# A change to a kernel

A Trainium2 kernel in raw Bass. Each change is traced through the code before it is run; then its result is given, and at the end why.

## The inputs

From the reference program:

~~~python
D_MODEL = 1024
BATCH = 1
SEQ = 1024
DEPTH = 2
DEC_BATCH = 8
DEC_SEQ = 8
PAST_LEN = 1024
PAGE_SIZE = 128
HEAD_DIM = 64
A_HEADS = 16
A_KV_HEADS = 4
A_GROUP = A_HEADS // A_KV_HEADS
A_WINDOW = 128
A_Q_W = A_HEADS * HEAD_DIM
A_KV_W = A_KV_HEADS * HEAD_DIM
A_QKV_WIDTH = A_Q_W + 2 * A_KV_W
B_SLOTS = 8
B_PATTERNS = ((128, 1), (512, 4), (2048, 16))
B_N_GROUPS = len(B_PATTERNS)
B_HEADS = B_N_GROUPS * B_SLOTS
B_MAX_WINDOW = max(w for w, _ in B_PATTERNS)
D_FF = -(-8 * D_MODEL // (3 * 256)) * 256
N_A_LAYERS = DEPTH // 2
N_B_LAYERS = DEPTH - N_A_LAYERS
BLOCK = 128
EPS = 1e-6
NEG = -1e30
kernel_name = 'yoco_swa_sink_dilated_decode_step'
_drawn_inputs = setup_inputs
def setup_inputs(seed: int = 0) -> dict:
    key = jax.random.key(seed)
    ks = jax.random.split(key, 18)
    wa = min(A_WINDOW, PAST_LEN)
    wb = min(B_MAX_WINDOW, PAST_LEN)
    def nrm(k, shape, scale=1.0):
        return scale * jax.random.normal(k, shape, jnp.float32)
    return {
        'x_prompt': nrm(ks[0], (BATCH, SEQ, D_MODEL)),
        'x_sample': nrm(ks[1], (DEC_BATCH, DEC_SEQ, D_MODEL)),
        'cache_a_k': nrm(ks[2], (N_A_LAYERS, DEC_BATCH, wa, A_KV_HEADS, HEAD_DIM)),
        'cache_a_v': nrm(ks[3], (N_A_LAYERS, DEC_BATCH, wa, A_KV_HEADS, HEAD_DIM)),
        'cache_b_k': nrm(ks[4], (DEC_BATCH, wb, B_SLOTS, HEAD_DIM)),
        'cache_b_v': nrm(ks[5], (DEC_BATCH, wb, B_SLOTS, HEAD_DIM)),
        'g_attn': 1.0 + nrm(ks[6], (DEPTH, D_MODEL), 0.05),
        'g_ffn': 1.0 + nrm(ks[7], (DEPTH, D_MODEL), 0.05),
        'w_qkv_a': nrm(ks[8], (N_A_LAYERS, D_MODEL, A_QKV_WIDTH), D_MODEL ** -0.5),
        'sinks_a': nrm(ks[9], (N_A_LAYERS, A_HEADS), 0.5),
        'w_o_a': nrm(ks[10], (N_A_LAYERS, A_Q_W, D_MODEL), A_Q_W ** -0.5),
        'g_kv': 1.0 + nrm(ks[11], (D_MODEL,), 0.05),
        'w_kv_s': nrm(ks[12], (D_MODEL, 2 * B_SLOTS * HEAD_DIM), D_MODEL ** -0.5),
        'w_q_b': nrm(ks[13], (N_B_LAYERS, D_MODEL, B_HEADS * HEAD_DIM), D_MODEL ** -0.5),
        'w_o_b': nrm(ks[14], (N_B_LAYERS, B_SLOTS * HEAD_DIM, D_MODEL), (B_SLOTS * HEAD_DIM) ** -0.5),
        'w_gate_up': nrm(ks[15], (DEPTH, D_MODEL, 2 * D_FF), D_MODEL ** -0.5),
        'w_down': nrm(ks[16], (DEPTH, D_FF, D_MODEL), D_FF ** -0.5),
        'g_final': 1.0 + nrm(ks[17], (D_MODEL,), 0.05),
    }
def setup_inputs(seed=0):
    import zlib
    import numpy as np
    out = dict(_drawn_inputs(seed))
    spreads = {}
    factors = {}
    for name, (base, spread) in spreads.items():
        noise = np.random.default_rng([zlib.crc32(name.encode()), seed]).standard_normal(out[name].shape)
        drawn = base * np.exp(spread * noise) if base else spread * noise
        out[name] = __import__('jax').numpy.asarray(drawn.astype(out[name].dtype))
    for name, factor in factors.items():
        out[name] = (out[name] * factor).astype(out[name].dtype)
    return out
~~~

## The kernel

This version passes the check below. Parts that the changes do not touch are left out, as marked.

~~~python
import numpy as np
import concourse.bass as bass
from concourse import mybir
from concourse.alu_op_type import AluOpType as ALU
F32 = mybir.dt.float32
F32R = mybir.dt.float32r
ACT = mybir.ActivationFunctionType
P = 128
DM = 1024
SEQ = 1024
NEWB, NEWT = 8, 8
NEW = NEWB * NEWT
TOK = SEQ + NEW
KT = DM // P
# ... lines 15 to 19 left out
DFF = -(-8 * DM // (3 * 256)) * 256
# ... lines 21 to 24 left out
SCALE = HD ** -0.5
UNSCALE = 1.0 / SCALE
CH = ((0, 384), (384, 384), (768, TOK - 768))
MT = -(-TOK // P)
FCH = (6, 6, 5, 5)
UROW = B_SLOTS * HD + 2 * B_SLOTS
# ... lines 31 to 37 stand in the diff
    out = [("kA", 2, KT), ("vA", 2, KT), ("qA", 8, KT), ("oA", 8, KT)]
    for l in range(2):
        if l == 1:
            out += [("kB", 4, KT), ("vB", 4, KT), ("qB", 12, KT), ("oB", 8, 4)]
        for c, n in enumerate(FCH):
            out += [(f"gu{l}{c}", 2 * n, KT), (f"dn{l}{c}", 8, n)]
    return out
class Plan:
    def __init__(self):
        self.first, self.groups, self.count, self.depth, self.order = {}, {}, {}, {}, []
        self.scaled = {}
        s = g = z = 0
        for name, n, nk in phases():
            self.first[name], self.groups[name], self.count[name], self.depth[name] = s, g, n, nk
            self.order.append(name)
            s += n
            self.scaled[name] = z
            z += n if name[:2] not in ("oA", "oB", "dn") else 0
            g += 0 if name[0] == "v" else n // 2
    def end(self, name):
        return self.first[name] + self.count[name]
    def next(self, name):
        at = self.order.index(name) + 1
# ... lines 61 to 63 left out
PLAN = Plan()
def program(nc, t):
    from contextlib import ExitStack
    ctx = ExitStack()
    with ctx:
        base = [16512]
        def at(name, shape, off, dt=F32):
            return nc.alloc_sbuf_tensor_at(name, shape, dt, offset=off)
# ... lines 72 to 76 left out
        XT = at("XT", [P, KT * TOK], take(KT * W4))
        o_xh, o_xl = take(KT * W4 + 256), take(KT * W4 + 256)
        XH = at("XH", [P, KT * TOK + 64], o_xh, F32R)
# ... lines 80 to 84 left out
        IDN = at("IDN", [P, P], take(512))
        ONES = at("ONES", [P, P], take(512))
        GAIN = at("GAIN", [P, 6 * KT], take(4 * 6 * KT))
# ... lines 88 to 90 left out
        STD = at("STD", [P, MT], take(64))
        RST = at("RST", [P, MT], take(64))
        EPSB = at("EPSB", [P, 1], take(4))
        SM = at("SM", [P, 96], take(384))
        R = base[0]
        assert R + 80000 <= 229344, R
        HH = at("HH", [P, FCH[0] * TOK], R, F32R)
        HL = at("HL", [P, FCH[0] * TOK], R + FCH[0] * W4, F32R)
        GT = at("GT", [P, TOK], R + 52224)
        HT = at("HT", [P, TOK], R + 56576)
# ... lines 101 to 107 stand in the diff
        TABA = at("TABA", [P, 16, 256], R + 50688)
        QNA = at("QNA", [P, 8, NEW], R + 67072)
        QNS = at("QNS", [P, 2, NEWB, 32], R + 69120)
        STG = at("STG", [P, 16, P], R + 71680)
        SB = at("SB", [P, 4, 2, 256], o_wh)
        PT = at("PT", [P, 2, 512], o_wl)
        OSB = at("OSB", [P, 2, 512], o_wl + 4096)
        KCA = at("KCA", [P, NEWB, 2, P], R)
        VCA = at("VCA", [P, NEWB, 256], R + 8192)
        PSA = at("PSA", [P, NEWB, 192], R + 16384)
        PTA = at("PTA", [P, NEWB, P], R + 22528)
        PTN = at("PTN", [P, NEWB, P], R + 26624)
        TSA = at("TSA", [P, P + 120], R + 30720)
        QB = at("QB", [P, 12 * SEQ], R)
        KB = at("KB", [P, 4 * SEQ], R + 49152)
        QNB = at("QNB", [P, 12, NEW], R + 65536)
        KNB = at("KNB", [P, 4, NEW], R + 68608)
        VNB = at("VNB", [P, 512], R + 69632)
        VST = at("VST", [P, MT, 512], R)
        WH2 = at("WH2", [P, 2, KT * P], R + 18432, F32R)
        WL2 = at("WL2", [P, 2, KT * P], R + 26624, F32R)
        VG = [at("VG0", [P, 8, 512], o_xh), at("VG1", [P, 8, 512], o_xh + 16384)]
        KP = [at("KP4", [P, 4 * SEQ], o_xl), at("KP16", [P, 4 * SEQ], o_xl + 16384)]
        TAB = [at("TAB1", [P, 8, 256], o_raw), at("TAB4", [P, 8, 256], R), at("TAB16", [P, 8, P], R + 8192)]
        UST = [at("UST0", [P, UROW], o_xh + 32768), at("UST1", [P, UROW], o_xl + 32768)]
        KC = at("KC", [P, 2, 4, KEPT], R + 12288)
        VC = at("VC", [P, 2, 6, 512], R + 36864)
        SQN = at("SQN", [P, NG, 4, 32], o_xl)
        TSB = at("TSB", [P, R16 + R4 + R1], o_xl + 1536)
        TSN = at("TSN", [P, NG, NEW], R + 79872)
        TSW = at("TSW", [P, NG, 120], o_xl + 6144)
        PSB = at("PSB", [P, 2, SCOLS], o_xl + 7584)
        PTS = at("PTS", [P, 7, P], o_xl + 18336)
        OM = at("OM", [P, 512], o_xl + 21920)
        OS = at("OS", [P, P], o_xl + 34400)
        PNB = at("PNB", [P, KEPT + NEW], o_xl + 23968)
# ... lines 144 to 150 stand in the diff
            kc0 kc1 vc0 vc1 tsb sb_tab sb_stage sb_zero sb_s sb_ttr sb_exp sb_p sb_tr sb_evA sb_evD sb_pv sb_os sb_otr sb_oh sb_ol
# ... lines 152 to 157 stand in the diff
            return ((PS[:, 3 * j:3 * j + 2, 0:384], 0, 768), (PS[:, 3 * j + 2:3 * j + 3, 0:CH[2][1]], 768, CH[2][1]))
        def like(ap, j_cols):
            return ap.rearrange("p (c n) -> p c n", c=2 if j_cols == 768 else 1)
        def loop(eng, lo, hi, body):
            if hi - lo == 1:
# ... lines 163 to 166 left out
        def groups_done(eng, name):
            for j in range(2):
                eng.wait_ge(S[f"free{j}"], PLAN.groups[name] + PLAN.count[name] // 2)
        def keys_of(b):
            w = t["bk_in"]
            w = w[b] if isinstance(b, int) else w[ds(b, 1)].rearrange("b f k -> (b f) k")
            return w.rearrange("(c p) k -> p c k", p=P)[:, :, 0:KEPT]
        def values_of(b):
            w = t["bv_in"]
            w = w[b] if isinstance(b, int) else w[ds(b, 1)].rearrange("b k d -> (b k) d")
# ... lines 177 to 183 left out
        def store_u(sp, body0, dst, g, lo=0, hi=4):
# ... lines 185 to 196 left out
        def store_q(n, j, r):
            q = QB[:, n * SEQ:(n + 1) * SEQ].rearrange("p (r i) -> p r i", r=r)
            for c, w in ((0, 384), (1, 384), (2, 256)):
                src = PS[:, 3 * j + c, 0:w].rearrange("p (i r) -> p r i", r=r)
                rb = RB[:, 384 * c:384 * c + w].rearrange("p (i r) -> p r i", r=r)
                nc.vector.tensor_tensor(q[:, :, 384 * c // r:(384 * c + w) // r], src, rb, ALU.mult)
            nc.vector.tensor_tensor(QNB[:, n, :], PS[:, 3 * j + 2, 256:320], RB[:, SEQ:TOK], ALU.mult).then_inc(S[f"free{j}"], 1)
# ... lines 204 to 211 left out
        def v_phase(eng, s, which, dst, is_act):
            for m in range(0 if is_act else 1, MT, 2):
                if m == MT - 1:
                    eng.wait_ge(S["slab"], s + 2)
                else:
                    eng.wait_ge(S["vps"], (MT - 1) * which + m + 1)
                if is_act:
                    nc.scalar.activation(dst(m), PS[:, v_bank(which, m), 0:256], ACT.Copy, scale=RST[:, m:m + 1]).then_inc(S["vev_act"], 1)
                else:
                    nc.vector.tensor_scalar(dst(m), PS[:, v_bank(which, m), 0:256], RST[:, m:m + 1], None, ALU.mult).then_inc(S["vev_dve"], 1)
        def raw_count(s, j):
            return (s - j) // 2 + 1 if isinstance(s, int) else (s - j + 2) // 2
        PLAN_S = [0, 4, 7, 11, 14]
        PLAN_H = [[1, 7, 13, 18], [23, 29, 35, 40]]
        @block.sync
        def _(sp):
            def slab(s, j, nk, src):
# ... lines 229 to 239 left out
            sp.dma_start(GAIN[:], t["gains"]).then_inc(S["gain"], 16)
            slabs("kA", t["w_kA"])
            for k in range(KT):
                sp.dma_start(XT[:, k * TOK:(k + 1) * TOK], t["xT"][k]).then_inc(xin[k], 16)
            sp.dma_start(IDN[:], t["ident"]).then_inc(S["const"], 16)
            slabs("vA", t["w_vA"])
            sp.wait_ge(S["sqs"], KT)
# ... lines 247 to 263 left out
            sp.wait_ge(S["wl"], PLAN.end("qB"))
            sp.dma_start(TAB[0][:], t["tabB1"]).then_inc(S["tab1"], 16)
            sp.wait_ge(S["slab"], PLAN.end("qB"))
# ... lines 267 to 300 left out
            def merge_load(b, j):
                src = t["u"][:, ds(b * P, P), :].rearrange("g p d -> p g d")
# ... lines 303 to 311 left out
                    sp.dma_start(VC[:, j], values_of(b)).then_inc(S[f"vc{j}"], 16)
                    sp.wait_ge(S["m_om"], b - 1)
                    merge_load(b, j)
            loop(sp, 1, 4, sample_loads)
            slabs("oB", t["w_oB"])
            for c in range(len(FCH)):
# ... lines 318 to 332 stand in the diff
            sp.wait_ge(S["rows_out"], 16 * 5)
        @block.gpsimd
        def _(pool):
            nc.gpsimd.memset(EPSB[:], EPS).then_inc(S["eps"], 1)
            nc.gpsimd.memset(SQS[:, TOK:], 0.0).then_inc(S["pad"], 1)
            nc.gpsimd.memset(ONES[:], 1.0).then_inc(S["ones"], 1)
            pool.wait_ge(S["gain"], 16)
            def scale(name, gain, lo=0, hi=None):
                s0, n = PLAN.first[name], PLAN.count[name]
                def pair(i):
                    for j in range(2):
# ... lines 344 to 346 left out
                        g = GAIN[:, gain * KT:(gain + 1) * KT].unsqueeze(2).to_broadcast([P, KT, P])
                        nc.gpsimd.tensor_tensor(w, w, g, ALU.mult).then_inc(S["scaled"], 1)
                loop(pool, lo, n // 2 if hi is None else hi, pair)
            scale("kA", 0)
            scale("vA", 0)
            scale("qA", 0, 0, 1)
# ... lines 353 to 371 left out
            pool.dma_start(t["avN"][P:P + NEW], VA[0:NEW, 8, :]).then_inc(S["rows_out"], 16)
# ... lines 373 to 389 left out
            pool.dma_start(t["bv"][SEQ:TOK], VST[0:NEW, 8, :]).then_inc(S["vst_out"], 16)
# ... lines 391 to 397 left out
            def reorder(p, x):
                r = PATTERNS[1 + x][1]
                nc.gpsimd.tensor_copy(KP[x][:, ds(p * SEQ, SEQ)].rearrange("p (r i) -> p r i", r=r),
                                      KB[:, ds(p * SEQ, SEQ)].rearrange("p (i r) -> p r i", r=r)).then_inc(S["kperm"], 1)
# ... lines 402 to 411 left out
            pool.wait_ge(S["slab"], PLAN.end("qB"))
# ... lines 413 to 428 left out
            def merge(b, j, staged):
                pool.wait_ge(S["sb_stage"], 2 * staged)
                pool.wait_ge(S["m_c"], b + 1)
                c = SM[:, 64:88].unsqueeze(2).to_broadcast([P, 24, HD])
                for g in range(NG):
                    u = MG[j][:, g, 0:512].rearrange("p (h d) -> p h d", h=8)
                    nc.gpsimd.tensor_tensor(u, u, c[:, 8 * g:8 * g + 8, :], ALU.mult).then_inc(S["m_add"], 1)
                pool.wait_ge(S["m_add"], 4 * b + 3)
                nc.gpsimd.tensor_tensor(MG[j][:, 0, 0:512], MG[j][:, 0, 0:512], MG[j][:, 1, 0:512], ALU.add).then_inc(S["m_add"], 1)
# ... lines 438 to 440 left out
                nc.gpsimd.tensor_tensor(OM[:], MG[j][:, 0, 0:512], MG[j][:, 2, 0:512], ALU.add).then_inc(S["m_om"], 1)
# ... lines 442 to 449 left out
                sample(2 * i + 2, False, 2 * i + 1)
                merge(2 * i + 1, 1, 2 * i + 3)
            loop(pool, 1, 3, pair)
            sample(7, False, 6)
            merge(6, 0, 8)
# ... lines 455 to 463 stand in the diff
            def split_hi(name, x, j, to=WH, after=2):
                s, nk = PLAN.first[name] + x, PLAN.depth[name]
                if not (isinstance(s, int) and s < 2):
                    act.wait_ge(S["slab"], s + 1 - after)
                if name[:2] in ("oA", "oB", "dn"):
                    act.wait_ge(S[f"raw{j}"], 16 * raw_count(s, j))
                else:
                    act.wait_ge(S["scaled"], PLAN.scaled[name] + x + 1)
                nc.scalar.copy(to[:, j, 0:nk * P], RAW[:, j, 0:nk * P]).then_inc(S["wh"], 1)
            def t_phase(name, evac, prefetch=True):
                s0, n = PLAN.first[name], PLAN.count[name]
                def pair(i, last=False):
                    for j in range(2):
                        if not last:
                            split_hi(name, 2 * i + j + 2, j)
                        elif prefetch and PLAN.next(name):
                            split_hi(PLAN.next(name), j, j)
                        if evac:
                            evac(i, j, s0 + 2 * i + j)
                loop(act, 0, n // 2 - 1, pair)
                pair(n // 2 - 1, True)
# ... lines 485 to 487 left out
            def squares(norm, k, j):
                q = KT * norm + k
                if not (isinstance(k, int) and q < 2):
                    act.wait_ge(S["sqs"], q - 1)
                nc.scalar.activation(SQ[:, j, :], XT[:, ds(k * TOK, TOK)], ACT.Square).then_inc(S["sq"], 1)
            def high(k):
                nc.scalar.copy(XH[:, ds(k * TOK, TOK)], XT[:, ds(k * TOK, TOK)]).then_inc(S["xh"], 1)
            def after_o(norm, name):
                act.wait_ge(S["slab"], PLAN.end(name))
                for k in range(KT - 1):
                    high(k)
                act.wait_ge(S["free1"], PLAN.groups[name] + KT // 2)
                high(KT - 1)
                squares(norm, KT - 1, 1)
            def roots(norm, columns=False):
                for c, (a, w) in enumerate(CH):
                    act.wait_ge(S["sums"], PLAN_S[norm] + c + 1)
                    nc.scalar.activation(RB[:, a:a + w], PS[:, 6 + c % 2, 0:w], ACT.Sqrt, bias=EPSB[:],
                                         scale=1.0 / DM).then_inc(S["std"], 1)
                if columns:
                    act.wait_ge(S["sums"], PLAN_S[norm] + 4)
                    nc.scalar.activation(STD[:], PS[:, 7, 0:MT], ACT.Sqrt, bias=EPSB[:], scale=1.0 / DM).then_inc(S["std"], 1)
# ... lines 510 to 514 left out
            act.wait_ge(S["eps"], 1)
            roots(0, True)
            t_phase("kA", None)
            act.wait_ge(S["rb"], 4)
# ... lines 519 to 521 left out
            def attention(units0, n_bodies, peel, widths, finish):
                def exp_unit(i, u, w):
                    U = units0 + 8 * i + u
                    act.wait_ge(S["ttr"], U + 1)
                    for kk in range(2):
                        h = 2 * u + kk
                        ins = nc.scalar.activation(SB[:, u % 4, kk, 0:w], SB[:, u % 4, kk, 0:w], ACT.Exp,
                                                   bias=SM[:, h:h + 1], scale=-1.0, accum_out=SM[:, 16 + h:17 + h])
                    ins.then_inc(S["exp"], 1)
                def evac(i, u, w):
# ... lines 532 to 535 left out
                    nc.scalar.copy(PT[:, 1, 0:2 * w], PS[:, 3, 0:2 * w]).then_inc(S["pev1"], 1)
# ... lines 537 to 552 left out
            def finish_a(i, prev, st, cur):
# ... lines 554 to 556 left out
                def hi(b, h):
                    act.wait_ge(S["otr"], 2 * b + h + 1)
                    dst = XH[:, 0:KT * TOK].rearrange("p (k n) -> p k n", k=KT)[:, 4 * h:4 * h + 4, ds(b * P, P)]
                    nc.scalar.copy(dst, PS[:, 6 + h, :].rearrange("p (k n) -> p k n", k=4)).then_inc(S["ohi"], 1)
# ... lines 561 to 568 left out
            act.wait_ge(S["slab"], PLAN.end("qA"))
            attention(0, 8, 1, lambda u, first: P if first else 256, finish_a)
            act.wait_ge(S["tsa"], 32)
            for b in range(NEWB):
                act.wait_ge(S["sa_ttr"], 2 * b + 2)
                nc.scalar.activation(PSA[:, b, :], PSA[:, b, :], ACT.Exp, bias=SM[:, b:b + 1], scale=-1.0,
                                     accum_out=SM[:, 16 + b:17 + b]).then_inc(S["sa_exp"], 1)
            nc.scalar.activation(SM[:, 32:40], SM[:, 0:8], ACT.Exp, bias=SINKS[:, 0:1]).then_inc(S["sa_es"], 1)
            for q in range(2):
                act.wait_ge(S["sa_tr"], q + 1)
                nc.scalar.copy(PTA[:, 4 * q:4 * q + 4, :], PS[:, 2 + q, :].rearrange("p (b n) -> p b n", b=4)).then_inc(S["sa_evA"], 1)
            for a in range(2):
                act.wait_ge(S["sa_pv"], a + 1)
                for kk in range(2):
# ... lines 583 to 588 stand in the diff
                    if not split and isinstance(k, int) and k == KT - 1:
                        return
                    act.wait_ge(S[f"free{j}"], PLAN.groups[name] + i + 1)
# ... lines 592 to 597 stand in the diff
            t_phase("oA", evac_sq(1, "oA"))
            after_o(1, "oA")
            roots(1)
            act.wait_ge(S["rows_out"], 48)
            def ffn(l):
                for c, nf in enumerate(FCH):
                    h0, fill0 = PLAN_H[l][c], PLAN.groups[f"gu{l}{c}"]
                    def evac_gu(i, j, s, h0=h0, fill0=fill0):
                        if j == 0:
                            act.wait_ge(S["free0"], fill0 + i + 1)
                            nc.scalar.activation(GT[:], GT[:], ACT.Silu).then_inc(S["silu"], 1)
                        else:
                            act.wait_ge(S["free1"], fill0 + i + 1)
                            nc.scalar.copy(HH[:, ds(i * TOK, TOK)], HT[:]).then_inc(S["hh"], 1)
# ... lines 612 to 620 stand in the diff
            roots(2, True)
            t_phase("kB", None)
            act.wait_ge(S["rb"], PLAN_S[2] + 4)
            for j in range(2):
                split_hi("vB", 2 + j, j, WH2, 4)
# ... lines 626 to 629 left out
            t_phase("qB", None, prefetch=False)
            act.wait_ge(S["slab"], PLAN.end("qB"))
            for g in range(NG):
                attention(64 + 32 * g, 4, int(g == 0), widths_b(g), None)
            def sample(b, j):
                act.wait_ge(S["sb_ttr"], 4 * b + 4)
                nc.scalar.activation(PSB[:, j, :], PSB[:, j, :], ACT.Exp, bias=SM[:, 3:4], scale=-1.0,
# ... lines 637 to 640 left out
            def sample_keys(b):
# ... lines 642 to 644 left out
                nc.scalar.copy(PTS[:, 0:4, :], PS[:, 5, :].rearrange("p (c n) -> p c n", c=4)).then_inc(S["sb_evA"], 1)
            def sample_out(b):
# ... lines 647 to 649 left out
                nc.scalar.copy(OS[:], PS[:, 7, 0:P]).then_inc(S["sb_os"], 1)
                act.wait_ge(S["sb_otr"], b + 1)
                for kk in range(2):
                    src = PS[64 * kk:64 * kk + 64, 2, 0:P].rearrange("p (a n) -> p a n", a=4)[:, :, 8 * kk:8 * kk + 8]
                    dst = XH[64 * kk:64 * kk + 64, 0:4 * TOK].rearrange("p (k n) -> p k n", k=4)[:, :, ds(SEQ + b * NEWT, NEWT)]
                    nc.scalar.copy(dst, src).then_inc(S["sb_oh"], 1)
            def merge_out(b):
                act.wait_ge(S["m_tr"], b + 1)
                dst = XH[:, 0:4 * TOK].rearrange("p (k n) -> p k n", k=4)[:, :, ds(b * P, P)]
                nc.scalar.copy(dst, PS[:, 0, :].rearrange("p (k n) -> p k n", k=4)).then_inc(S["m_hi"], 1)
# ... lines 660 to 675 left out
            batch(8, 0)
            merge_out(7)
            act.wait_ge(S["rows_out"], 80)
            start("oB")
            t_phase("oB", evac_sq(3, "oB"))
# ... lines 681 to 692 stand in the diff
                dve.wait_ge(S["wh"], s + 1)
                nc.vector.tensor_tensor(lo[:, j, 0:nk * P], RAW[:, j, 0:nk * P], hi[:, j, 0:nk * P].bitcast(F32),
                                        ALU.subtract).then_inc(S["wl"], 1)
            def t_phase(name, evac, prefetch=True, peel=False):
                s0, n, nk = PLAN.first[name], PLAN.count[name], PLAN.depth[name]
                def pair(i, last=False):
                    for j in range(2):
                        s = s0 + 2 * i + j
                        if not last:
                            split_lo(s + 2, j, nk)
                        elif prefetch and PLAN.next_depth(name):
                            split_lo(s + 2, j, PLAN.next_depth(name))
                        if evac:
                            evac(i, j, s)
                if peel:
                    pair(0)
                loop(dve, int(peel), n // 2 - 1, pair)
                pair(n // 2 - 1, True)
# ... lines 711 to 713 left out
            def low(x, k, j=None):
                dve.wait_ge(S["xh"], KT * x + k + 1)
                nc.vector.tensor_tensor(XL[:, ds(k * TOK, TOK)], XT[:, ds(k * TOK, TOK)],
                                        XH[:, ds(k * TOK, TOK)].bitcast(F32), ALU.subtract).then_inc(S["xn"], 1)
            def add_squares(norm, k, j):
                dve.wait_ge(S["sq"], KT * norm + k + 1)
                if isinstance(k, int) and k == 0:
                    if norm:
                        dve.wait_ge(S["sums"], PLAN_S[norm])
                    nc.vector.tensor_copy(SQS[:, 0:TOK], SQ[:, 0, :]).then_inc(S["sqs"], 1)
                else:
                    dve.wait_ge(S["sqs"], KT * norm + k)
                    nc.vector.tensor_tensor(SQS[:, 0:TOK], SQS[:, 0:TOK], SQ[:, j, :], ALU.add).then_inc(S["sqs"], 1)
            def rstd(norm, columns=False):
                for c, (a, w) in enumerate(CH):
                    dve.wait_ge(S["std"], PLAN_S[norm] + c + 1)
                    nc.vector.reciprocal(RB[:, a:a + w], RB[:, a:a + w]).then_inc(S["rb"], 1)
                if columns:
                    dve.wait_ge(S["std"], PLAN_S[norm] + 4)
                    nc.vector.reciprocal(RST[:], STD[:]).then_inc(S["rb"], 1)
                dve.wait_ge(S["rb"], PLAN_S[norm] + 3 + columns)
# ... lines 735 to 745 left out
            def evac_kA(i, j, s):
                dve.wait_ge(S["slab"], s + 1)
# ... lines 748 to 753 left out
            def evac_rows(dst, new):
                def evac(i, j, s):
                    dve.wait_ge(S["slab"], s + 1)
# ... lines 757 to 759 left out
                    times_rms(new[:, ds(n, 1), :].rearrange("p a n -> p (a n)"), j, SEQ, NEW).then_inc(S[f"free{j}"], 1)
                return evac
            t_phase("qA", evac_rows(QA, QNA), prefetch=False)
            def attention(units0, n_bodies, peel, widths, table, loaded, init, stats, stats_read, norm, extra):
                first_of_all = lambda i: i == 0 and units0 in (0, 64)
                def scores(i, u, w):
# ... lines 766 to 773 left out
                    for kk in range(2):
                        h = 2 * u + kk
                        ins = nc.vector.tensor_tensor_reduce(
                            out=SB[:, u % 4, kk, 0:w], in0=PS[:, u % 2, kk * w:(kk + 1) * w], in1=table(u, kk, w),
                            scale=-SCALE, scalar=init(h), op0=ALU.add, op1=ALU.min, accum_out=SM[:, h:h + 1])
# ... lines 779 to 809 left out
            def stats_a(b, h):
                dve.wait_ge(S["esink"], 2 * b + h + 1)
                lo = 8 * h
                nc.vector.tensor_tensor(SM[:, 64 + lo:72 + lo], SM[:, 16 + lo:24 + lo], SM[:, 48 + lo:56 + lo], ALU.add).then_inc(S["rl"], 1)
                dve.wait_ge(S["rl"], 4 * b + 2 * h + 1)
                nc.vector.reciprocal(SM[:, 80 + lo:88 + lo], SM[:, 64 + lo:72 + lo]).then_inc(S["rl"], 1)
            def norm_a(b, h):
# ... lines 817 to 821 left out
                nc.vector.tensor_tensor(OSB[:, h, :].rearrange("p (a d) -> p a d", a=8),
                                        PS[:, 4 + h, :].rearrange("p (a d) -> p a d", a=8),
                                        SM[:, 80 + lo:88 + lo].unsqueeze(2).to_broadcast([P, 8, HD]),
                                        ALU.mult).then_inc(S[f"onorm{h}"], 1)
            def extra_a(i, prev, st, cur):
# ... lines 827 to 831 left out
                def lo_part(b, h):
                    dve.wait_ge(S["ohi"], 2 * b + h + 1)
                    xl = XL[:, 0:KT * TOK].rearrange("p (k n) -> p k n", k=KT)[:, 4 * h:4 * h + 4, ds(b * P, P)]
                    xh = XH[:, 0:KT * TOK].rearrange("p (k n) -> p k n", k=KT)[:, 4 * h:4 * h + 4, ds(b * P, P)]
                    nc.vector.tensor_tensor(xl, PS[:, 6 + h, :].rearrange("p (k n) -> p k n", k=4),
                                            xh.bitcast(F32), ALU.subtract).then_inc(S["olo"], 1)
# ... lines 838 to 846 left out
            nc.vector.tensor_scalar(NSINK[:], SINK[:], -1.0, None, ALU.mult).then_inc(S["nsink"], 1)
            dve.wait_ge(S["nsink"], 1)
            dve.wait_ge(S["slab"], PLAN.end("qA"))
# ... lines 850 to 853 left out
            nc.vector.tensor_scalar(SINKS[:, 1:2], SINKS[:, 0:1], -1.0, None, ALU.mult).then_inc(S["nsink"], 1)
# ... lines 855 to 859 left out
            for b in range(NEWB):
# ... lines 861 to 866 left out
                nc.vector.tensor_tensor_reduce(out=PSA[:, b, P:192], in0=PS[:, b % 2, P:192], in1=TSA[:, w0:w0 + 64],
                                               scale=-SCALE, scalar=SM[:, 8 + b:9 + b], op0=ALU.add, op1=ALU.min,
                                               accum_out=SM[:, b:b + 1]).then_inc(S["sa_ttr"], 1)
            dve.wait_ge(S["sa_es"], 1)
            nc.vector.tensor_tensor(SM[:, 40:48], SM[:, 16:24], SM[:, 32:40], ALU.add).then_inc(S["sa_p"], 1)
            dve.wait_ge(S["sa_p"], 1)
            nc.vector.reciprocal(SM[:, 48:56], SM[:, 40:48]).then_inc(S["sa_p"], 1)
            dve.wait_ge(S["sa_p"], 2)
            nc.vector.tensor_tensor(PSA[:], PSA[:], SM[:, 48:56].unsqueeze(2).to_broadcast([P, NEWB, 192]),
                                    ALU.mult).then_inc(S["sa_p"], 1)
# ... lines 877 to 879 left out
            for a in range(2):
                for kk in range(2):
                    dve.wait_ge(S["sa_out"], 2 * a + kk + 1)
                    src = PS[64 * kk:64 * kk + 64, 6 + a, :].rearrange("p (b k g i) -> p k g b i", b=8, k=2, g=4)[:, kk]
                    xh, xl = (X[64 * kk:64 * kk + 64, 0:KT * TOK].rearrange("p (k n) -> p k n", k=KT)[:, 4 * a:4 * a + 4, SEQ:TOK]
                              .rearrange("p g (b i) -> p g b i", b=8) for X in (XH, XL))
                    nc.vector.tensor_tensor(xl, src, xh.bitcast(F32), ALU.subtract).then_inc(S["sa_outlo"], 1)
            def add_residual(n, j, s):
                dve.wait_ge(S["slab"], s + 1)
# ... lines 889 to 892 left out
            def evac_res(norm=None, split=False, late=False):
                def evac(i, j, s):
                    n = 2 * i + j
                    if late and isinstance(n, int) and n == KT - 1:
                        return
                    add_residual(n, j, s)
                    if norm is not None and not (isinstance(n, int) and n == 0):
                        add_squares(norm, n - 1, 1 - j)
                        if split:
                            low(norm, n - 1)
                return evac
            def after_o(norm, name):
                dve.wait_ge(S["slab"], PLAN.end(name))
# ... lines 906 to 914 left out
            t_phase("oA", evac_res(1, late=True), peel=True)
            after_o(1, "oA")
            rstd(1)
            dve.wait_ge(S["rows_out"], 48)
            def ffn(l):
                for c, nf in enumerate(FCH):
                    h0, fill0 = PLAN_H[l][c], PLAN.groups[f"gu{l}{c}"]
                    def evac_gu(i, j, s, h0=h0, fill0=fill0):
                        dve.wait_ge(S["slab"], s + 1)
                        if j == 0:
                            dve.wait_ge(S["free1"], fill0 + i)
                            times_rms(GT[:, 0:768], 0, 0, 768)
                            times_rms(GT[:, 768:TOK], 0, 768, 320).then_inc(S["free0"], 1)
                            dve.wait_ge(S["silu"], h0 + i)
                            nc.vector.tensor_tensor(GT[:], GT[:], RB[:], ALU.mult).then_inc(S["gt"], 1)
                            return
                        dve.wait_ge(S["gt"], h0 + i)
                        dve.wait_ge(S["hx"], h0 + i)
                        for n, (ps, off, w) in enumerate(bank_parts(1)):
                            ins = nc.vector.tensor_tensor(like(HT[:, off:off + w], w), like(GT[:, off:off + w], w), ps, ALU.mult)
                        ins.then_inc(S["free1"], 1)
                        dve.wait_ge(S["hh"], h0 + i)
                        nc.vector.tensor_tensor(HL[:, ds(i * TOK, TOK)], HT[:], HH[:, ds(i * TOK, TOK)].bitcast(F32),
# ... lines 938 to 946 stand in the diff
            dve.sem_inc(S["hx"], 1)
            ffn(0)
            rstd(2, True)
            t_phase("kB", evac_rows(KB, KNB))
            for j in range(2):
# ... lines 952 to 960 left out
            for n in range(PLAN.count["qB"]):
                if n < PLAN.count["qB"] - 2:
                    split_lo(s0 + n + 2, n % 2, KT)
                dve.wait_ge(S["slab"], s0 + n + 1)
# ... lines 965 to 979 left out
            dve.wait_ge(S["slab"], PLAN.end("qB"))
# ... lines 981 to 988 left out
            def sample(b, j):
                nc.vector.tensor_copy(TSN[:], TSW[:, :, ds(56 - 8 * b, NEW)]).then_inc(S["sb_tab"], 1)
# ... lines 991 to 995 left out
                for bank, c0, w, tab, off in segs:
                    nc.vector.tensor_tensor_reduce(out=PSB[:, j, off:off + w], in0=PS[:, bank, c0:c0 + w], in1=tab,
                                                   scale=-SCALE, scalar=1e38 if n == 0 else SM[:, n - 1:n], op0=ALU.add,
# ... lines 999 to 1002 left out
                nc.vector.tensor_tensor_reduce(out=PSB[:, j, 1152:SCOLS].rearrange("p (g n) -> p g n", g=NG),
                                               in0=PS[:, 1, P:P + NG * NEW].rearrange("p (g n) -> p g n", g=NG),
                                               in1=TSN[:], scale=-SCALE, scalar=SM[:, 2:3],
                                               op0=ALU.add, op1=ALU.min, accum_out=SM[:, 3:4]).then_inc(S["sb_ttr"], 1)
            def weights(b, j):
# ... lines 1008 to 1017 left out
                nc.vector.tensor_tensor(SM[:, 16:40].rearrange("p (g h) -> p g h", g=NG),
                                        SM[:, 40:64].rearrange("p (g h) -> p g h", g=NG), m[:, :, 520:528],
                                        ALU.mult).then_inc(S["m_sum"], 1)
                dve.wait_ge(S["m_sum"], 3 * b + 1)
                nc.vector.tensor_reduce(SM[:, 88:96], SM[:, 16:40].rearrange("p (g h) -> p h g", g=NG),
                                        mybir.AxisListType.X, ALU.add).then_inc(S["m_sum"], 1)
                dve.wait_ge(S["m_sum"], 3 * b + 2)
                nc.vector.reciprocal(SM[:, 16:24], SM[:, 88:96]).then_inc(S["m_sum"], 1)
# ... lines 1026 to 1028 left out
                nc.vector.tensor_tensor(SM[:, 64:88].rearrange("p (g h) -> p g h", g=NG),
                                        SM[:, 40:64].rearrange("p (g h) -> p g h", g=NG),
                                        SM[:, 16:24].unsqueeze(1).to_broadcast([P, NG, 8]), ALU.mult).then_inc(S["m_c"], 1)
            def sums(b, j):
                q = PSB[:, j, :]
                dve.wait_ge(S["sb_exp"], b + 1)
                if not (isinstance(b, int) and b == 0):
                    dve.wait_ge(S["sb_tr"], 2 * b)
                nc.vector.reciprocal(SM[:, 9:10], SM[:, 8:9]).then_inc(S["sb_p"], 1)
                nc.vector.tensor_tensor(q[:, 512:768], q[:, 512:768], q[:, 256:512], ALU.add).then_inc(S["sb_p"], 1)
                nc.vector.tensor_tensor(q[:, 1152:1216], q[:, 1152:1216], q[:, 1216:1280], ALU.add).then_inc(S["sb_p"], 1)
                dve.wait_ge(S["sb_p"], 6 * b + 3)
                r1 = q[:, 512:1024].rearrange("p (c n) -> p c n", c=2)[:, :, 192:256]
                nc.vector.tensor_tensor(r1, r1, q[:, 1024:1152].rearrange("p (c n) -> p c n", c=2), ALU.add).then_inc(S["sb_p"], 1)
                nc.vector.tensor_tensor(q[:, 1152:1216], q[:, 1152:1216], q[:, 1280:1344], ALU.add).then_inc(S["sb_p"], 1)
                dve.wait_ge(S["sb_p"], 6 * b + 5)
                rl = SM[:, 9:10]
                nc.vector.tensor_scalar(PNB[:, 0:256], q[:, 0:256], rl, None, ALU.mult)
                nc.vector.tensor_scalar(PNB[:, 256:768], q[:, 512:1024], rl, None, ALU.mult)
                nc.vector.tensor_scalar(PNB[:, 768:832], q[:, 1152:1216], rl, None, ALU.mult).then_inc(S["sb_p"], 1)
# ... lines 1049 to 1066 left out
            def batch(b, j):
                if not (isinstance(b, int) and b == 0):
                    sample_keys(b - 1)
                if not (isinstance(b, int) and b == NEWB):
                    sample(b, j)
                    weights(b, j)
                    sums(b, j)
# ... lines 1074 to 1083 left out
            batch(8, 0)
            merge_out(7)
            start("oB")
            dve.wait_ge(S["rows_out"], 80)
            t_phase("oB", evac_res(3, late=True), peel=True)
# ... lines 1089 to 1098 stand in the diff
            def tiles(x, first=0):
                return lambda k, a, n: x[:, (k + first) * TOK + a:(k + first) * TOK + a + n]
            def slab(s, j, nk, hi, lo, fill, operand):
                pe.wait_ge(S["wl"], s + 1)
                if not (isinstance(fill, int) and fill == 0):
                    pe.wait_ge(S[f"free{j}"], fill)
                for k in range(nk):
                    if operand:
                        operand(k)
                    for n, (w, x) in enumerate(((WH, hi), (WH, lo), (WL, hi))):
                        for c, (a, width) in enumerate(CH):
                            ins = mm(PS[:, 3 * j + c, 0:width], w[:, j, k * P:(k + 1) * P], x(k, a, width),
                                     start=(k == 0 and n == 0), stop=(k == nk - 1 and n == 2))
                ins.then_inc(S["slab"], 1)
            def t_phase(name, hi, lo, operand, norm=None, columns=False):
                s0, n, nk, g0 = PLAN.first[name], PLAN.count[name], PLAN.depth[name], PLAN.groups[name]
                def pair(i):
                    for j in range(2):
                        slab(s0 + 2 * i + j, j, nk, hi, lo, g0 + i, operand)
                        if norm is not None and isinstance(i, int) and i + j == 0:
                            sums(norm, columns)
                if norm is not None:
                    pair(0)
                loop(pe, 0 if norm is None else 1, n // 2, pair)
            def sums(norm, columns=False):
                pe.wait_ge(S["sqs"], KT * (norm + 1))
                for c, (a, w) in enumerate(CH):
                    if c == 2:
                        pe.wait_ge(S["std"], PLAN_S[norm] + 1)
                    mm(PS[:, 6 + c % 2, 0:w], ONES[:], SQS[:, a:a + w], start=True, stop=True).then_inc(S["sums"], 1)
                if columns:
                    pe.wait_ge(S["std"], PLAN_S[norm] + 2)
                    for m in range(MT):
                        ins = mm(PS[:, 7, m:m + 1], SQS[:, m * P:(m + 1) * P], ONES[:, 0:1], start=True, stop=True)
                    ins.then_inc(S["sums"], 1)
            def v_phase(s, which, norm, hi=WH, lo=WL, after=None):
                pe.wait_ge(S["wl"], s + 2)
                for m in range(MT):
                    n = m + MT * (which == 2)
                    if n == 0:
                        pe.wait_ge(S["std"], PLAN_S[norm] + 4)
# ... lines 1140 to 1149 left out
                    if m == MT - 1:
                        ins.then_inc(S["slab"], 2)
# ... lines 1152 to 1156 left out
            def xn_ready(x):
                return lambda k: pe.wait_ge(S["xn"], KT * x + k + 1)
# ... lines 1159 to 1272 left out
            def ffn(l):
                for c, nf in enumerate(FCH):
# ... lines 1275 to 1277 left out
                    t_phase(f"dn{l}{c}", tiles(HH), tiles(HL), lambda k: pe.wait_ge(S["hx"], h0 + k + 1))
# ... lines 1279 to 1336 left out
            def sample_values(b, j, first=False):
# ... lines 1338 to 1346 left out
                nc.tensor.transpose(PS[0:NEW, 6, 256:384], PNB[:, KEPT:KEPT + NEW], IDN[:]).then_inc(S["sb_tr"], 1)
# ... lines 1348 to 1366 left out
                nc.tensor.transpose(PS[:, 2, 0:P], OS[:], IDN[:]).then_inc(S["sb_otr"], 1)
# ... lines 1368 to 1379 left out
            loop(pe, 1, 3, pair)
            sample_scores(7, 1)
            sample_values(6, 0)
            sample_values(7, 1)
            merged(7)
            pe.wait_ge(S["sb_ol"], 16)
# ... lines 1386 to 1392 stand in the diff
    d = -(np.float32(slope) * dist.astype(np.float32)) * np.float32(UNSCALE)
    return np.where(valid, d, np.float32(NEG)).astype(np.float32)
def key_order():
    k = np.arange(PAST)
    low, near = k % 16 < 8, k >= PAST // 2
    return np.concatenate([k[low & ~near], k[low & near], k[~low & near], k[~low & ~near]])
def a_head(u, kk):
    return A_GRP * (2 * (u // A_GRP) + kk) + u % A_GRP
def host_tables():
# ... lines 1402 to 1418 left out
    dn = i[:, None] - w
# ... lines 1420 to 1439 left out
def kernel(**inputs):
# ... lines 1441 to 1462 left out
    for l in range(2):
        gu, dn = x["w_gate_up"][l], x["w_down"][l]
# ... lines 1465 to 1502 left out
~~~

## The check

Each version is built for the chip and then run in the instruction-level simulator with its race detector on. The run must end, and the outputs must be finite and agree with the reference within bounds. A version can fail by a data race, a semaphore race, a deadlock, NaN or inf, wrong values, a read of memory that it has not written, or a refusal by the build. The simulator fills memory that was never written with NaN and refuses most reads of bytes that still belong to an earlier tile.

## Change 1, to the kernel above

~~~diff
--- before.py
+++ after.py
@@ -31,7 +31,7 @@
 KEPT = 768
 LAG = 3
 PV_LAG = LAG + 2
-YPOOL = 2
+BY_DVE, BY_POOL = (0, 1, 2, 3, 4, 7), (5, 6)
 R16, R4, R1 = 512, 512, 128
 SCOLS = R16 + R4 + R1 + NG * NEW
 def phases():
@@ -101,7 +101,7 @@
         SQ = at("SQ", [P, 2, TOK], R + 60928)
         RB = at("RB", [P, TOK], R + 71680)
         SQS = at("SQS", [P, MT * P], R + 76032)
-        YT = at("YT", [P, KT, TOK], R)
+        YT = at("YT", [P, KT, TOK], o_xh)
         QA = at("QA", [P, 8 * SEQ], R)
         KA = at("KA", [P, 2 * TOK], R + 32768)
         VA = at("VA", [P, MT, 256], R + 41472)
@@ -144,7 +144,7 @@
         MG = [at("MG0", [P, NG, UROW], o_xl + 27296), at("MG1", [P, NG, UROW], R)]
         PS = ctx.enter_context(nc.psum_tensor("PS", [P, 8, 512], F32))
         names = """raw0 raw1 wh wl slab free0 free1 vps vev_act vev_dve const ones gain pad
-            sq sqs sums std rb eps xh xn silu gt yg yp yt yout scaled hh hx
+            sq sqs sums std rb eps xh xn silu gt yg yp yt yout tres tsq tcol tstd trst trow trb scaled hh hx
             stage clear score ttr exp tr pev0 pev1 pv dsink esink rl stat onorm0 onorm1 otr ohi olo
             tabA nsink tab1 tab4 tab16 kperm vnew vst_out vg0 vg1 ust0 ust1
             cA tsa sa_q sa_s sa_ttr sa_exp sa_es sa_p sa_tr sa_evA sa_evD sa_pv sa_out sa_outlo
@@ -152,6 +152,7 @@
             turn mg0 mg1 m_min m_d m_w m_sum m_c m_add m_om m_tr m_hi m_lo rows_out copies""".split()
         S = {n: ctx.enter_context(nc.semaphore("s_" + n)) for n in names}
         xin = [ctx.enter_context(nc.semaphore(f"s_xin{k}")) for k in range(KT)]
+        rows = PS[:].rearrange("p b n -> p (b n)")
         block = ctx.enter_context(nc.Block())
         ds = bass.ds
         def bank_parts(j):
@@ -318,15 +319,11 @@
                 copies(sp, 4 + c)
                 slabs(f"gu1{c}", t[f"w_gu1{c}"])
                 slabs(f"dn1{c}", t[f"w_dn1{c}"])
-            for k in range(KT):
-                if k < 2 * YPOOL:
-                    k = k // 2 if k % 2 == 0 else KT - YPOOL + k // 2
+            for k in (0, 1, 5, 2, 3, 6, 4, 7):
+                if k in BY_DVE:
+                    sp.wait_ge(S["yt"], BY_DVE.index(k) + 1)
                 else:
-                    k -= YPOOL
-                if k < KT - YPOOL:
-                    sp.wait_ge(S["yt"], k + 1)
-                else:
-                    sp.wait_ge(S["yp"], k - (KT - YPOOL) + 1)
+                    sp.wait_ge(S["yp"], BY_POOL.index(k) + 1)
                 sp.dma_start(t["yT"][k], YT[:, k, :]).then_inc(S["yout"], 16)
             sp.wait_ge(S["yout"], 16 * KT)
             sp.wait_ge(S["copies"], 16 * 18)
@@ -455,9 +452,9 @@
             merge(7, 1, 8)
             for c in range(len(FCH)):
                 scale(f"gu1{c}", 4)
-            pool.wait_ge(S["rb"], PLAN_S[4] + 3)
-            for n, k in enumerate(range(KT - YPOOL, KT)):
-                pool.wait_ge(S["yg"], n + 1)
+            pool.wait_ge(S["trb"], 1)
+            for k in BY_POOL:
+                pool.wait_ge(S["yg"], k + 1)
                 nc.gpsimd.tensor_tensor(YT[:, k, :], YT[:, k, :], RB[:], ALU.mult).then_inc(S["yp"], 1)
         @block.scalar
         def _(act):
@@ -583,6 +580,10 @@
                     src = PS[64 * kk:64 * kk + 64, 6 + a, :].rearrange("p (b k g i) -> p k g b i", b=8, k=2, g=4)[:, kk]
                     dst = XH[64 * kk:64 * kk + 64, 0:KT * TOK].rearrange("p (k n) -> p k n", k=KT)[:, 4 * a:4 * a + 4, SEQ:TOK]
                     nc.scalar.copy(dst.rearrange("p g (b i) -> p g b i", b=8), src).then_inc(S["sa_out"], 1)
+            def by_gain(k):
+                g = GAIN[:, ds(5 * KT + k, 1)]
+                nc.scalar.activation(YT[:, ds(k, 1), :].rearrange("p a n -> p (a n)"), XT[:, ds(k * TOK, TOK)], ACT.Copy,
+                                     scale=g).then_inc(S["yg"], 1)
             def evac_sq(norm, name, split=False):
                 def evac(i, j, s):
                     k = 2 * i + j
@@ -592,6 +593,8 @@
                     squares(norm, k, j)
                     if split:
                         high(k)
+                    if norm == 4:
+                        by_gain(k)
                 return evac
             act.wait_ge(S["pv"], 64)
             start("oA")
@@ -612,9 +615,6 @@
                     t_phase(f"gu{l}{c}", evac_gu)
                     if c == len(FCH) - 1:
                         t_phase(f"dn{l}{c}", evac_sq(2 + 2 * l, f"dn{l}{c}", split=l == 0))
-                        if l == 1:
-                            act.wait_ge(S["free1"], PLAN.groups[f"dn{l}{c}"] + KT // 2)
-                            squares(4, KT - 1, 1)
                     else:
                         t_phase(f"dn{l}{c}", None)
             ffn(0)
@@ -681,12 +681,17 @@
             after_o(3, "oB")
             roots(3)
             ffn(1)
-            act.wait_ge(S["slab"], PLAN.end("dn13"))
-            for k in range(KT - YPOOL, KT):
-                g = GAIN[:, 5 * KT + k:5 * KT + k + 1]
-                nc.scalar.activation(YT[:, k, :], XT[:, k * TOK:(k + 1) * TOK], ACT.Copy, scale=g).then_inc(S["yg"], 1)
-                if k == KT - YPOOL:
-                    roots(4)
+            nc.scalar.activation(STD[:, 0:1], EPSB[:], ACT.Sqrt)
+            for c, (a, w) in enumerate(CH):
+                act.wait_ge(S["tres"], c + 1)
+                nc.scalar.activation(SQ[:, 1, a:a + w], XT[:, (KT - 1) * TOK + a:(KT - 1) * TOK + a + w],
+                                     ACT.Square).then_inc(S["tsq"], 1)
+            act.wait_ge(S["tcol"], 1)
+            nc.scalar.activation(STD[0:NEW, MT - 1:MT], PS[0:NEW, 6, MT - 1:MT], ACT.Sqrt, bias=EPSB[0:NEW], scale=1.0 / DM)
+            nc.scalar.activation(STD[:, 0:MT - 1], PS[:, 6, 0:MT - 1], ACT.Sqrt, bias=EPSB[:], scale=1.0 / DM).then_inc(S["tstd"], 1)
+            by_gain(KT - 1)
+            act.wait_ge(S["trow"], 1)
+            nc.scalar.copy(RB[:], rows[:, 0:TOK]).then_inc(S["trb"], 1)
         @block.vector
         def _(dve):
             def split_lo(s, j, nk, hi=WH, lo=WL):
@@ -938,9 +943,9 @@
                                                 ALU.subtract).then_inc(S["hx"], 1)
                     t_phase(f"gu{l}{c}", evac_gu)
                     if c == len(FCH) - 1:
-                        t_phase(f"dn{l}{c}", evac_res(2 + 2 * l, split=l == 0), peel=True)
-                        add_squares(2 + 2 * l, KT - 1, 1)
+                        t_phase(f"dn{l}{c}", evac_res(2 + 2 * l, split=l == 0, late=l == 1), peel=True)
                         if l == 0:
+                            add_squares(2, KT - 1, 1)
                             low(2, KT - 1)
                     else:
                         t_phase(f"dn{l}{c}", evac_res())
@@ -1089,10 +1094,18 @@
             after_o(3, "oB")
             rstd(3)
             ffn(1)
-            rstd(4)
-            for k in range(KT - YPOOL):
-                nc.vector.scalar_tensor_tensor(YT[:, k, :], XT[:, k * TOK:(k + 1) * TOK],
-                                               GAIN[:, 5 * KT + k:5 * KT + k + 1], RB[:], ALU.mult, ALU.mult).then_inc(S["yt"], 1)
+            add_squares(4, KT - 2, 0)
+            dve.wait_ge(S["slab"], PLAN.end("dn13"))
+            for c, (a, w) in enumerate(CH):
+                x = XT[:, (KT - 1) * TOK + a:(KT - 1) * TOK + a + w]
+                nc.vector.tensor_tensor(x, x, PS[:, 3 + c, 0:w], ALU.add).then_inc(S["tres"], 1)
+            dve.wait_ge(S["tstd"], 1)
+            nc.vector.reciprocal(RST[0:NEW, MT - 1:MT], STD[0:NEW, MT - 1:MT])
+            nc.vector.reciprocal(RST[:, 0:MT - 1], STD[:, 0:MT - 1]).then_inc(S["trst"], 1)
+            dve.wait_ge(S["trow"], 1)
+            for k in BY_DVE:
+                dve.wait_ge(S["yg"], k + 1)
+                nc.vector.tensor_tensor(YT[:, k, :], YT[:, k, :], rows[:, 0:TOK], ALU.mult).then_inc(S["yt"], 1)
         @block.tensor
         def _(pe):
             mm = nc.tensor.matmul
@@ -1386,7 +1399,21 @@
             pe.wait_ge(S["m_lo"], 8)
             t_phase("oB", tiles(XH), tiles(XH, 4), None)
             ffn(1)
-            sums(4)
+            pe.wait_ge(S["sqs"], 5 * KT - 1)
+            for m in range(MT):
+                if m % 3 == 0:
+                    pe.wait_ge(S["tsq"], m // 3 + 1)
+                n = min(P, TOK - m * P)
+                mm(PS[0:n, 6, m:m + 1], SQS[:, m * P:m * P + n], ONES[:, 0:1], start=True, stop=False)
+                ins = mm(PS[0:n, 6, m:m + 1], SQ[:, 1, m * P:m * P + n], ONES[:, 0:1], start=False, stop=True)
+            ins.then_inc(S["tcol"], 1)
+            pe.wait_ge(S["trst"], 1)
+            groups_done(pe, "dn12")
+            pe.wait_ge(S["free0"], PLAN.groups["dn13"] + KT // 2)
+            for m in range(MT):
+                n = min(P, TOK - m * P)
+                ins = nc.tensor.transpose(rows[:, m * P:m * P + n], RST[0:n, m:m + 1].to_broadcast([n, P]), IDN[0:n, 0:n])
+            ins.then_inc(S["trow"], 1)
 def slopes(n):
     return np.asarray(2.0 ** (-8.0 * (np.arange(n) + 1) / n), dtype=np.float32)
 def penalty(slope, dist, valid):
~~~

### Trace

1. Hunks in order.
- h1: `YPOOL` becomes `BY_DVE` (0,1,2,3,4,7) and `BY_POOL` (5,6).
- h2: `YT` moves from `R` to `o_xh`, over XH.
- h3: new semaphores `tres tsq tcol tstd trst trow trb`.
- h4: `rows`, a flat [P, 4096] view of PS.
- h5: SP stores in order 0,1,5,2,3,6,4,7; waits on `yt`, `yp`.
- h6: Pool waits on `trb` and `yg`, multiplies YT[5], YT[6] by RB.
- h7, h8: `by_gain(k)` on ACT writes YT[k], increments `yg`; called from `evac_sq` for norm 4.
- h9: ACT loses the `free1` wait and `squares(4, 7, 1)`.
- h10: new ACT tail: STD, SQ[:,1], PS bank 6, RB, `rows`; `roots(4)` removed.
- h11: DVE `late=l == 1`; the last `add_squares` only for l = 0.
- h12: new DVE tail: XT[7], banks 3-5, RST, YT, `rows`; `rstd(4)` removed.
- h13: PE tail replaces `sums(4)`: matmuls into bank 6, transposes into `rows`.

2. YT over XH. YT is 8·1088·4 = 34816 bytes, and `o_xh` took KT·W4 + 256, so it fits. Is XH still read when `by_gain(0)` writes? The last reader is the PE in gu13; dn13 reads HH and HL. `by_gain(k)` follows a wait on `free{j}` ≥ groups+i+1, which DVE increments after its wait on `slab` ≥ s+1 for a dn13 slab. `slab` rides on the last matmul of each slab, so gu13's reads are complete. Closed. Every YT[k] is written under that name by `by_gain` before it is read.

3. `yg` count. The printed early return `if not split and isinstance(k, int) and k == KT - 1` skips k = 7. Trips i = 0..2 give k = 0..5, the last pair gives k = 6, so `yg` = 7; the tail's `by_gain(7)` makes 8. `yg` = k+1 therefore matches tile k for DVE (1,2,3,4,5,8) and Pool (6,7). `yt` reaches 6 and `yp` 2; SP's largest waits are 6 and 2. `by_gain(7)` reads XT[7] after ACT passed `tres` ≥ 3.

4. `sq` and `sqs`. Norm 4 starts at 32. ACT squares k = 0..6: `sq` = 39. DVE in the phase adds n−1 for n = 1..6, tiles 0..5, `sqs` = 38; n = 7 returns early. `add_squares(4, 6, 0)` waits `sq` ≥ 39, `sqs` ≥ 38, reads SQ[:,0] (k = 6 has j = 0), gives 39. PE waits `5 * KT - 1` = 39. Agreed.

5. SQ[:,1] rewrite. It held tile 5, read by the add that made `sqs` 38. DVE waits `sqs` ≥ 38 before the `tres` adds, and ACT waits on `tres`. Ordered.

6. Tile 7 residual. The last slab has j = 1, banks 3, 4, 5. DVE waits `slab` ≥ end("dn13") and adds widths 384, 384, 320 with one PSUM input each. `free1` loses its final increment if `add_residual` holds it (those lines are left out); the printed waiter on that value was removed in h9, and the new `groups_done(pe, "dn12")` asks only groups["dn13"]. No deadlock.

7. Bank 6 matmuls. m = 0,3,6 wait `tsq` 1,2,3; columns 0-383, 384-767, 768-1087 match CH. For m = 8, n = 64. Each group closes before the next `start=True`, which clears bits and keeps data (the Trainium skill, "PSUM — Partial Sum Buffer"). ACT reads after `tcol`, with partitions 0:64 for column 8, exactly what was written. The earlier reads of bank 6 in `roots(3)` lie far up the `rb` chain.

8. Transposes. `rows[:, 0:1088]` is banks 0, 1 and 64 columns of bank 2; each 128-column piece lies in one bank. Input [n, 128] gives output [128, n], fp32 throughout. Previous readers of banks 0-2: tile 6's residual, covered by `free0` ≥ groups+4. Whether the builder accepts a zero-step `to_broadcast` operand for a transpose, the Trainium skill does not say; nothing is concluded from it.

9. Split writes with one increment. STD column 8 is written without an increment, then columns 0-7 carry `tstd`; the same for RST and `trst`. The ACT and DVE queues are strict FIFO and the second instruction carries the completion, as `exp_unit` also arranges; the two writes are disjoint.

10. Neighbours on ACT: `nc.scalar.activation(STD[:, 0:1], EPSB[:], ACT.Sqrt)` carries no increment. Later `activation(STD[:, 0:MT - 1], ...)` writes column 0 again. Is there a chain from the first write to the second? The Square after it increments `tsq`; PE waits on it, increments `tcol`, and ACT waits on `tcol` before the second write. With FIFO order the `tsq` increment covers the earlier write. Closed. Earlier readers of STD (`rstd(2, True)`) were awaited by ACT through `rb`.

11. Readers of `rows` after `trow`. ACT: `act.wait_ge(S["trow"], 1)` then `nc.scalar.copy(RB[:], rows[:, 0:TOK])`. DVE: `dve.wait_ge(S["trow"], 1)`, then per k `wait_ge(S["yg"], k + 1)` and `tensor_tensor(YT[:, k, :], YT[:, k, :], rows[:, 0:TOK], ALU.mult)`. Does anything keep the two apart? For k = 0, `yg` ≥ 1 was met during dn13, so both engines are released by the same increment of `trow`. DVE never waits on `trb`; only Pool does. ACT waits on no `yt`. The wait `yg` ≥ 8 refers to `by_gain(7)`, which precedes the copy and orders nothing after it. Both read banks 0, 1, 2 on all 128 partitions, from column 0 onward, at the same moment. The Trainium skill, "PSUM — Partial Sum Buffer", states that any two engines on one bank and quadrant collide, a ScalarE read against a VectorE read included, with an error status and wrong data for the readers. This is a bank conflict with no ordering on any schedule.

12. Comparison with a printed case: in `finish_a`, ACT reads banks 6+h, and DVE's `lo_part` reads them only after `ohi`. The same holds for `sa_out`. The earlier code keeps reader pairs apart; the new tail has no such wait.

13. RB rewrite by ACT. Last readers are DVE's gu13 evacuations, done before `tres`, which ACT awaited. Pool reads after `trb`. Values: (acc + residual)·gain·rstd, as before; the sum is tiles 0-6 in SQS plus tile 7 in SQ[:,1].

14. Weighing. Counts, values and written-ness close in steps 2-10 and 13. The one fault that follows from printed lines is step 11: ACT and DVE read PSUM banks 0-2 unordered. A refusal of the broadcast transpose would come earlier but rests on no known rule. A pass is possible only if the detector ignores read-against-read in a bank. The forecast is a data race by PSUM bank conflict.

Verdict before the run: it fails with a data race (chance of passing: 35 in 100).

### Result

The version failed with a data race.

~~~text
PsumBankConflict: PSUM bank conflict (core 0): DVE READ(PS) and the earlier Activation READ(PS) both use PSUM bank 0, partitions 0-31, and nothing orders them: the earlier instruction is Activation instruction #906 and engine DVE is only synchronized with Activation instructions through #904.
Prior Instruction I-3815 : ACT TensorCopy wait:S[s_trow]>=1 out=[dt.float32@RB_70_set:[[1088, 128], [1, 1088]]] in=[dt.float32@PS_set:[[4096, 128], [1, 1088]]]  update:S[s_trb]++1
Current Instruction I-6951 : DVE TensorTensor wait:S[s_yg]>=1 out=[dt.float32@YT_72_set:[[8704, 128], [1, 1088]]] in=[dt.float32@YT_72_set:[[8704, 128], [1, 1088]], dt.float32@PS_set:[[4096, 128], [1, 1088]]] op=AluOpType.mult  update:S[s_yt]++1
~~~

## Trying a fix

Step 11 found it: Activation #906 is the `trb` copy, whose bank 0 read DVE's first `yt` multiply meets with ACT known only through #904. DVE needs the copy's completion; `trb` carries it, so DVE's own wait is the place. No other printed tail pair shares a bank unordered.

~~~diff
--- before.py
+++ after.py
@@ -1103,5 +1103,5 @@
             nc.vector.reciprocal(RST[0:NEW, MT - 1:MT], STD[0:NEW, MT - 1:MT])
             nc.vector.reciprocal(RST[:, 0:MT - 1], STD[:, 0:MT - 1]).then_inc(S["trst"], 1)
-            dve.wait_ge(S["trow"], 1)
+            dve.wait_ge(S["trb"], 1)
             for k in BY_DVE:
                 dve.wait_ge(S["yg"], k + 1)
~~~

The copy increments `trb` on completion, so every DVE read of `rows` follows it, and the copy's own wait on `trow` still orders those reads after the transposes. ACT waits for nothing that DVE does after `trst`, so no cycle arises; counts and space stay as they were. Pool's wait on `trb` is unaffected. The remaining risk is a fault later in the tail, or wrong values, that the stop at the first multiply hid. Chance of passing: 90 in 100.

The patched version passed the check.

The run confirms that the wait on `trb` closes the fault, with finite and correct outputs; it was not run on a chip. It cures: DVE's reads of `rows` now follow the copy, and `trow` still reaches DVE through ACT. It gives up the overlap of the copy with DVE's first multiply. The mixed reading, `rows` for DVE and `RB` for Pool, is kept, and no printed place needs the same repair.

## Why change 1 failed

The rule is the one that step 11 names: two engines may not use one bank and quadrant at once, read against read included. Before the change, ACT alone read the sums of squares from banks 6 and 7 in `roots(4)`, and DVE and Pool took the result from `RB` in SBUF. On a chip the same page gives a collision error with status 1004 and mostly wrong data for colliding readers.

The trace in hindsight. Step 11 decided it. Step 6 holds a false count: `groups_done(pe, "dn12")` asks groups["dn12"] + 4, which is groups["gu13"], five below groups["dn13"], since `gu13` stands between the two phases. The wait is lower than the step says, so its conclusion of no deadlock stands. Step 8's doubt over the `to_broadcast` transpose operand is settled for the build and the simulator only: the patched version was built with it and gave correct values. Steps 9 and 10 take an increment to cover the same engine's earlier write as well. The check accepts this, since the patched version keeps those lines and passes; the run shows nothing about the chip. Step 6 rested on the left-out body of `add_residual`, as did the `free` increments in steps 2 and 8. The chance of 35 gave too much to a detector ignoring read against read; it does not.

To carry over. When a change lets ScalarE and VectorE both read PSUM, list the banks and quadrants each one reads. Where both use one quadrant of one bank, they need an order between them, or one must move to another bank or quadrant, even though both only read.
